# A change to a kernel

A Trainium2 kernel in raw Bass. Each change is traced through the code before it is run; then its result is given, and at the end why.

## The inputs

From the reference program:

~~~python
D_MODEL = 1024
BATCH = 1
SEQ = 1024
DEPTH = 1
N_ATTN_HEADS = 8
HEAD_DIM = 64
ATTN_WIDTH = N_ATTN_HEADS * HEAD_DIM
CONV_GROUPS = 8
CONV_WIDTH = 512
CONV_K = 3
D_FF = 4 * D_MODEL
PLE_DIM = 256
Q_BLOCK = 128
EPS = 1e-6
SPLIT_SIZES = (ATTN_WIDTH, ATTN_WIDTH, ATTN_WIDTH, CONV_WIDTH, CONV_WIDTH, CONV_WIDTH, D_MODEL, D_MODEL)
SPLIT_POINTS = tuple(int(v) for v in np.cumsum(SPLIT_SIZES)[:-1])
D_IN = sum(SPLIT_SIZES)
DEPTH_2 = 2
N_MEM = 256
BLOCK_Q = 128
MIX_WIDTH = D_MODEL
MEM_WIDTH = D_MODEL // 4
MAIN_WIDTH = MIX_WIDTH - MEM_WIDTH
MEM_HEADS = 4
MEM_DIM = MEM_WIDTH // MEM_HEADS
MLA_V = 64
MLA_HEADS = MAIN_WIDTH // MLA_V
MLA_NOPE = 64
MLA_ROPE = 32
MLA_QK = MLA_NOPE + MLA_ROPE
Q_LORA = 384
KV_LORA = 256
ROPE_THETA = 10000.0
MAX_POS_OFFSET = 4096
FOX_DIM = 64
FOX_HEADS = MAIN_WIDTH // FOX_DIM
N_A = (DEPTH_2 + 1) // 2
N_B = DEPTH_2 // 2
A_IN = Q_LORA + KV_LORA + MLA_ROPE + MEM_WIDTH + MIX_WIDTH
_drawn_inputs = setup_inputs
def setup_inputs(seed=0):
    out = dict(first_inputs(seed))
    for name, value in second_inputs(seed + 1).items():
        if name != "x":
            out[name + "_2"] = value
    return out
def setup_inputs(seed=0):
    import zlib
    import numpy as np
    out = dict(_drawn_inputs(seed))
    spreads = {}
    factors = {'g_ple': 8.0,
     'norm_pre_2': 5.145,
     'norm_post_2': 7.744,
     'mem_norm_2': 8.0,
     'q_norm_a_2': 8.0,
     'kv_norm_a_2': 8.0}
    for name, (base, spread) in spreads.items():
        noise = np.random.default_rng([zlib.crc32(name.encode()), seed]).standard_normal(out[name].shape)
        drawn = base * np.exp(spread * noise) if base else spread * noise
        out[name] = __import__('jax').numpy.asarray(drawn.astype(out[name].dtype))
    for name, factor in factors.items():
        out[name] = (out[name] * factor).astype(out[name].dtype)
    return out
~~~

## The kernel

This version passes the check below. Parts that the changes do not touch are left out, as marked.

~~~python
from contextlib import ExitStack
import numpy as np
import concourse.bass as bass
from concourse import mybir
F32 = mybir.dt.float32
F32R = mybir.dt.float32r
I32 = mybir.dt.int32
ALU = mybir.AluOpType
ACT = mybir.ActivationFunctionType
AX = mybir.AxisListType
P = 128
S = 1024
D = 1024
KT = D // P
HALF = 512
N_MEM = 256
EPS = 1e-6
SB_PAIRS = 4
# ... lines 19 to 22 left out
FOX_PAIRS = 6
MAIN_TILES = 6
# ... lines 25 to 29 left out
C_ID, C_ONE, C_TRI, C_REST = 0, 128, 256, 384
# ... lines 31 to 33 left out
C_EPS = 1552
N_CONST = 1554
V_PRE, V_POST, V_MLP, V_POSTMLP, V_PLE = 0, 8, 16, 24, 32
V_PRE2, V_POST2, V_MEM = 40, 56, 72
V_QN, V_KVN = 80, 83
# ... lines 39 to 46 left out
TOTAL_SLABS = sum(N_SLABS.values())
class Tally:
    def __init__(self):
        self.counts = {}
    def now(self, what):
        return self.counts.get(what if isinstance(what, str) else id(what), 0)
    def take(self, what, k=1):
        before = self.now(what)
        self.counts[what if isinstance(what, str) else id(what)] = before + k
        return before
    def next(self, what, k=1):
        return self.take(what, k) + k
def program(nc, wall, vecs, consts, xt, pt, memt, pos, spill_x, spill_o, spill_out, spill_gate, out):
# ... lines 60 to 62 left out
    def sem(name):
        return ctx.enter_context(nc.semaphore(name))
# ... lines 65 to 73 left out
    wh = sb("wh", [P, 2, KT, P], F32R)
    wl = sb("wl", [P, 2, KT, P], F32R)
    with nc.sbuf_tensor("xold_t", [P, KT, S], F32) as xold_t, nc.sbuf_tensor("z_t", [P, KT, S], F32) as z_t:
# ... lines 77 to 79 left out
                                      for n in ("qa2_h", "qa2_l", "ka2_h", "ka2_l"))
        va2_h, va2_l = (second.enter_context(nc.sbuf_tensor(n, [P, 8, 64], F32R)) for n in ("va2_h", "va2_l"))
# ... lines 82 to 88 stand in the diff
        with ExitStack() as s:
            if unit or extra:
                s.enter_context(nc.sbuf_tensor(name + "_below", [P, unit * UNIT // 4 + extra // 4], F32))
            t = s.enter_context(nc.sbuf_tensor(name, shape, dt))
        return t
    assert region + UNITS * UNIT <= nc.sbuf_usable_end, (region, nc.sbuf_usable_end)
    gate_t = z_t
    ident, ones = con[:, C_ID:C_ID + P], con[:, C_ONE:C_ONE + P]
    x_t = at(0, "x_t", [P, KT, S], F32)
    y_t = at(8, "y_t", [P, KT, S], F32)
    sq = [at(24 + i, f"sq{i}", [P, S], F32) for i in range(2)]
    diag = at(26, "diag", [P, S], F32)
    nt = [at(22 + i, f"nt{i}", [P, S], F32) for i in range(2)]
    pads = [(at(8 + 4 * i, f"qp_h{i}", [P, 2, S], F32R), at(10 + 4 * i, f"qp_l{i}", [P, 2, S], F32R)) for i in range(2)]
# ... lines 103 to 134 left out
    prob = [[at(16, "prob00", [P, S], F32), at(17, "prob01", [P, S], F32)],
            [at(22, "prob10", [P, S], F32), at(23, "prob11", [P, S], F32)]]
# ... lines 137 to 148 stand in the diff
    qf = at(19, "qf", [P, S], F32)
    ang = [at(26, "ang0", [P, S], F32), at(19, "ang1", [P, S], F32), at(18, "ang2", [P, S], F32)]
    posi = at(15, "posi", [P, S], I32)
    kf = [(at(4 + 2 * i, f"kf_h{i}", [P, S], F32R), at(5 + 2 * i, f"kf_l{i}", [P, S], F32R)) for i in range(2)]
    vf = [(at(18 + 2 * i, f"vf_h{i}", [P, 8, P], F32R), at(19 + 2 * i, f"vf_l{i}", [P, 8, P], F32R)) for i in range(2)]
    fvt = at(0, "fvt", [P, S], F32)
# ... lines 155 to 164 stand in the diff
    raw_in, out_in = [sem(f"raw_in{i}") for i in range(2)], [sem(f"out_in{i}") for i in range(4)]
    ot_out, spill_done, end_out = map(sem, ("ot_out", "spill_done", "end_out"))
    w_high, w_split, slab_begun, work_done = map(sem, ("w_high", "w_split", "slab_begun", "work_done"))
    work_free = [sem(f"work_free{i}") for i in range(2)]
    act_end, dve_end, act_chain, dve_chain = map(sem, ("act_end", "dve_end", "act_chain", "dve_chain"))
    const_ready = sem("const_ready")
    high_ready, tile_ready, tile_split = map(sem, ("high_ready", "tile_ready", "tile_split"))
    sq_ready, sq_used, rt_ready, diag_ready = map(sem, ("sq_ready", "sq_used", "rt_ready", "diag_ready"))
    nt_ready, nh_ready, norm_ready = map(sem, ("nt_ready", "nh_ready", "norm_ready"))
    upd_ready, final_ready = map(sem, ("upd_ready", "final_ready"))
    ln_ready, sp_ready, sph_ready, spl_ready = map(sem, ("ln_ready", "sp_ready", "sph_ready", "spl_ready"))
    tri_done, d_ready, pwh_ready, pwl_ready = map(sem, ("tri_done", "d_ready", "pwh_ready", "pwl_ready"))
    av_done, oh_ready, o_ready = map(sem, ("av_done", "oh_ready", "o_ready"))
    abs_ready, ea_ready, pw_ready, rest_done = map(sem, ("abs_ready", "ea_ready", "pw_ready", "rest_done"))
    z_done, z_free, piece_done, piece_free = map(sem, ("z_done", "z_free", "piece_done", "piece_free"))
    op_left, o_in = map(sem, ("op_left", "o_in"))
# ... lines 181 to 188 stand in the diff
        n = t.next("end")
        eng.wait_ge(act_end, n)
        eng.wait_ge(dve_end, n)
    SB_UNITS = []
    for pair in range(SB_PAIRS):
# ... lines 194 to 202 left out
        pair, u = divmod(step, NU // SB_PAIRS)
# ... lines 204 to 211 left out
    def attention_steps(heads, pieces):
        table, group = pieces
        steps = []
# ... lines 215 to 224 stand in the diff
        return [(0, min(keys, HALF))] + ([(HALF, keys)] if keys > HALF else [])
    @block.sync
    def _(sp):
        sp.dma_start(con[:], consts).then_inc(init_in, 16)
        sp.dma_start(vec[:], vecs).then_inc(init_in, 16)
        for k in range(KT):
            sp.dma_start(x_t[:, k, :], xt[k * P:(k + 1) * P, :]).then_inc(x_in[k], 16)
# ... lines 232 to 245 left out
    def _(pool):
# ... lines 247 to 259 left out
        if TOTAL_SLABS % 2:
            last = TOTAL_SLABS - 1
            split(0, (8 * last + 16, last, last + 1))
    @block.tensor
    def _(pe):
        t = Tally()
        def work():
            w = t.take("work")
            if w >= 2:
                pe.wait_ge(work_free[w % 2], w // 2)
            return w, w % 2
        def evacuated(w):
            pe.wait_ge(work_free[w % 2], w // 2 + 1)
        def slab():
            s = t.take("slab")
            pe.wait_ge(w_split, s + 1)
            t.fresh = True
            return s % 2
# ... lines 278 to 290 left out
        def product(ks, rh, rl, n=S, ready=None, sl=None):
            sl = slab() if sl is None else sl
            w, slot = work()
            proj(slot, sl, ks, rh, rl, n, ready)
            return w
        def transposes(src, n):
# ... lines 297 to 299 left out
            m.then_inc(work_done, 1)
            return w
        def square_sums(k, ktiles, n, bank=0):
            pe.wait_ge(sq_ready, t.next(sq_ready))
            if k == 0:
                pe.matmul(ob[:, bank, 0:8], zero_r[:, :].bitcast(F32), ones[:, 0:8], start=True, stop=True, skip_group_check=True)
            at_slot = t.take("sq") % 2
            for j in range(n // P):
                m = pe.matmul(ob[:, bank, j:j + 1], sq[at_slot][:, j * P:(j + 1) * P], ones[:, 0:1],
                              start=False, stop=True, skip_group_check=True)
# ... lines 310 to 320 stand in the diff
            norm_row(n)
# ... lines 322 to 327 left out
        def norm_tiles(ktiles):
            base = t.take(norm_ready, ktiles)
            return lambda i: pe.wait_ge(norm_ready, base + i + 1)
# ... lines 331 to 333 left out
        ready = norm_tiles(KT)
# ... lines 335 to 402 left out
        for piece in ("q", "k", "v", "vt"):
# ... lines 404 to 437 left out
        def from_split(ktiles):
            base = t.take(tile_split, ktiles)
            return lambda i: pe.wait_ge(tile_split, base + i + 1)
        ready = from_split(KT)
# ... lines 442 to 444 left out
        ready = norm_tiles(KT)
# ... lines 446 to 465 left out
        ready = from_split(2)
# ... lines 467 to 478 left out
        ready = norm_tiles(KT)
        for layer in range(2):
# ... lines 481 to 488 left out
        ready = norm_tiles(KT)
        def attend(heads, pieces, project, q_of, k_of, v_of, rows, keys_of, causal, bias=None):
# ... lines 491 to 524 left out
            def values(n, g, j):
# ... lines 526 to 531 left out
                last = j == keys_of(c) // 256 - 1
# ... lines 533 to 540 left out
            for now, before, piece, following in attention_steps(heads, pieces):
# ... lines 542 to 551 left out
                if piece:
                    project(piece, following)
                for j in range(groups):
                    values(before, turned[j], j)
# ... lines 556 to 588 stand in the diff
        state = {}
        def latent_piece(piece, h):
            if piece == "q":
                state["slab"] = slab()
# ... lines 593 to 598 left out
        for piece in ("q", "kv", "vt"):
# ... lines 600 to 605 left out
        ready = norm_tiles(KT)
        memory_attention(1, ready)
        product(range(KT), hh, hl)
        def fox_piece(piece, pair):
# ... lines 610 to 612 left out
            else:
                state[piece] = product(range(KT), hh, hl)
        for piece in ("q", "k", "v", "vt"):
            fox_piece(piece, 0)
# ... lines 617 to 623 stand in the diff
    ccol = lambda c, rows=slice(0, P): con[rows, c:c + 1]
    LO, HI = slice(0, 64), slice(64, P)
    @block.scalar
    def _(act):
        t = Tally()
        def work():
            w = t.take("work")
            act.wait_ge(work_done, w + 1)
            return w, w % 2
        def skip(n=1):
            t.take("work", n)
        def evacuated(w):
            act.wait_ge(work_free[w % 2], w // 2 + 1)
        def chain(ins):
            ins.then_inc(act_chain, 1)
            act.wait_ge(act_chain, t.next(act_chain))
        def copy(out_, in_, scale=1.0):
            return act.activation(out_, in_, ACT.Copy, scale=scale)
        def take_out(dst, func=ACT.Copy, n=S, **kw):
            w, slot = work()
            act.activation(dst, ps[:, slot, 0:n], func, **kw).then_inc(work_free[slot], 1)
            return w
        def square(src, n=S):
            i = t.take(sq_used)
            if i >= 2:
                act.wait_ge(sq_used, i - 1)
# ... lines 650 to 663 stand in the diff
            copy(dst, ps[:, slot, :]).then_inc(work_free[slot], 1)
        def norm_tiles(ktiles, n, dst):
            for k in range(ktiles):
                act.wait_ge(nt_ready, t.next(nt_ready))
                copy(dst[:, k, :], nt[k % 2][:, 0:n]).then_inc(nh_ready, 1)
        def updated():
            base = t.take(upd_ready, KT)
            return lambda i: act.wait_ge(upd_ready, base + i + 1)
        def q_pair(q):
            w, slot = work()
            copy(q[LO, 0, :], ps[LO, slot, :], SCALE_64)
            copy(q[HI, 1, :], ps[HI, slot, :], SCALE_64).then_inc(high_ready, 1)
# ... lines 676 to 690 left out
        for piece in ("q", "k", "v", "vt"):
            w, slot = work()
            sb_take(piece, 0, slot, work_free[slot])
        for step in range(NU + 4):
# ... lines 695 to 738 left out
            piece, _, tiles, pair, number = sb_piece(step)
# ... lines 740 to 751 left out
        base = t.take(tile_ready, KT)
        for m in range(KT):
            if base + m > 0:
                act.wait_ge(tile_ready, base + m)
# ... lines 756 to 758 left out
        act.wait_ge(work_done, t.now("work"))
        act.wait_ge(tile_ready, base + KT)
        act.dma_start(x_t[:, :, :], xt.rearrange("(k p) s -> p k s", p=P)).then_inc(xold_in, 16)
        for k in range(KT):
            copy(hh[:, k, :], mix_t[:, k, :]).then_inc(high_ready, 1)
# ... lines 764 to 770 stand in the diff
        for c in range(nch + 1):
            if c < nch:
                for j in range(2):
                    take_out(fr[:, :], ACT.Relu)
                    act.wait_ge(tile_ready, t.next(tile_ready))
                    copy(f_h[c % 2][:, j, :], ff[:, :]).then_inc(high_ready, 1)
# ... lines 777 to 781 left out
            elif c == nch:
                for m in range(KT):
                    w = t.take("work")
                    evacuated(w)
# ... lines 786 to 792 stand in the diff
        act.wait_ge(p_in, 16)
        for k in range(2):
            copy(p_h[:, k, :], p_t[:, k, :]).then_inc(high_ready, 1)
        for m in range(KT):
            take_out(y_t[:, m, :])
        base = t.take(tile_ready, KT)
        for m in range(KT):
            if m > 0:
                act.wait_ge(tile_ready, base + m)
# ... lines 802 to 805 left out
        spilled = [0]
# ... lines 807 to 815 left out
        for layer in range(2):
            for j in range(2):
                w, slot = work()
                copy(km_h[layer][:, j, :], ps[:, slot, 0:N_MEM]).then_inc(high_ready, 1)
            for j in range(2):
                take_out(mv[:, :], n=N_MEM)
                w, slot = work()
# ... lines 823 to 829 stand in the diff
                g = t.take("pt")
                act.wait_ge(pt_done, g + 1)
                copy(pt_h[g % 2][:, :], aux[:, g % 2, :]).then_inc(pth_ready, 1)
            for now, before, piece, following in attention_steps(heads, pieces):
                groups = keys_of(before % 4) // 256 if before is not None else 0
                for i in range(2):
                    if i < groups:
                        turned()
                    if now is not None:
                        keys = keys_of(now % 4)
                        w = t.take("work")
                        j = (2 * now + i) % 4
                        act.wait_ge(nm_ready, t.next(nm_ready))
                        act.activation(prob[now % 2][i][:, 0:keys], ps[:, w % 2, 0:keys], ACT.Exp, bias=nm[:, j:j + 1],
                                       scale=1.0, accum_out=rsum[:, j:j + 1]).then_inc(work_free[w % 2], 1)
                if piece:
                    project(piece, following)
                for _ in range(2, groups):
                    turned()
                if before is not None:
                    h, c = divmod(before, 4)
                    rows = (LO, HI)[h % 2]
                    o = t.take("oa")
                    act.wait_ge(oa_done, o + 1)
                    if c == 0 and h % 2 == 0:
                        if t.now(ot_out) > 0:
                            act.wait_ge(ot_out, t.now(ot_out))
                    copy(ot[rows, c * 256:(c + 1) * 256], ob[0:64, o % 2, 0:256]).then_inc(oa_taken, 1)
                    if c == 3 and h % 2 == 1:
# ... lines 859 to 940 stand in the diff
                copy(qf[LO, :], ps[LO, slot, :], SCALE_MLA).then_inc(qn_ready, 1)
                act.wait_ge(rope_ready, t.next(rope_ready))
                copy(qa[h % 2][0][:, :], qf[:, :]).then_inc(high_ready, 1)
            elif piece == "kv":
                w, slot = work()
                chain(copy(kvf[:, :], ps[:, slot, :]))
                copy(ka[h % 2][0][LO, :], kvf[LO, :]).then_inc(high_ready, 1)
            else:
                w, slot = work()
                copy(va[h % 2][0][:, :, :], ps[:, slot, :].rearrange("p (k f) -> p k f", k=8)[:, :, 64:P]).then_inc(high_ready, 1)
# ... lines 951 to 964 stand in the diff
        evacuated(w)
        chain(act.activation(fe[:, :], fx[:, :], ACT.Abs))
        chain(act.activation(fe[:, :], fe[:, :], ACT.Exp, scale=-1.0))
        act.activation(fe[:, :], fe[:, :], ACT.Ln, bias=ccol(C_ONE), scale=1.0).then_inc(ln_ready, 1)
        def fox_piece(piece, pair):
            if piece == "q":
                q_pair(pads[pair % 2][0])
            elif piece == "k":
                w, slot = work()
                copy(kf[pair % 2][0][:, :], ps[:, slot, :]).then_inc(high_ready, 1)
            elif piece == "v":
                take_out(fvt[:, :])
# ... lines 977 to 987 stand in the diff
        def work():
            w = t.take("work")
            dve.wait_ge(work_done, w + 1)
            return w, w % 2
        def skip(n=1):
            t.take("work", n)
        def evacuated(w):
            dve.wait_ge(work_free[w % 2], w // 2 + 1)
# ... lines 996 to 998 left out
        def chain(ins):
            dve.wait_ge(dve_chain, link(ins))
        def low(dst, src, hi):
            return dve.tensor_tensor(dst, src, hi.bitcast(F32), ALU.subtract)
# ... lines 1003 to 1042 stand in the diff
                i = dve.memset(q[LO, 1, :].bitcast(F32), 0.0)
            return i
        def q_pair(q_high, q_low):
            w, slot = work()
            dve.wait_ge(high_ready, t.next(high_ready))
            for h, rows in ((0, LO), (1, HI)):
                i = dve.scalar_tensor_tensor(out=q_low[rows, h, :], in0=ps[rows, slot, :], scalar=SCALE_64,
                                             in1=q_high[rows, h, :].bitcast(F32), op0=ALU.mult, op1=ALU.subtract)
            i.then_inc(work_free[slot], 1)
# ... lines 1052 to 1073 left out
        for piece in ("q", "k", "v", "vt"):
            w, slot = work()
            sb_take(piece, 0, slot, work_free[slot])
        for step in range(NU + 4):
# ... lines 1078 to 1124 left out
            piece, _, tiles, pair, number = sb_piece(step)
# ... lines 1126 to 1189 left out
        for m in range(KT):
# ... lines 1191 to 1193 left out
            dve.tensor_tensor(x_t[:, m, :], x_t[:, m, :], pg[:, :], ALU.add).then_inc(tile_ready, 1)
        barrier(dve, t, dve_end)
        norm(m_t, KT, N_MEM, V_MEM, m_h, m_l)
        for layer in range(2):
            for j in range(2):
                w, slot = work()
                low_out(km_l[layer][:, j, :], km_h[layer][:, j, :], ps[:, slot, 0:N_MEM], slot)
            for j in range(2):
                skip()
                w, slot = work()
# ... lines 1204 to 1210 stand in the diff
                i = (2 * n + qi) % 4
                dve.tensor_reduce(nm[:, i:i + 1], ps[:, slot, 0:keys_of(n % 4)], AX.X, ALU.max, negate=True).then_inc(nm_ready, 1)
                return w
            def normed(n, qi, w):
                i = (2 * n + qi) % 4
                evacuated(w)
                chain(dve.reciprocal(rinv[:, i:i + 1], rsum[:, i:i + 1]))
                p = prob[n % 2][qi][:, 0:keys_of(n % 4)]
                dve.tensor_scalar(p, p, rinv[:, i:i + 1], None, ALU.mult).then_inc(pn_ready, 1)
            def turned():
                g = t.take("pt")
                dve.wait_ge(pth_ready, t.next(pth_ready))
                low(pt_l[g % 2][:, :], aux[:, g % 2, :], pt_h[g % 2][:, :]).then_inc(ptl_ready, 1)
            def forget_terms(n):
                h, c = divmod(n, 4)
                dve.tensor_scalar(a_head[:, c * 256:(c + 1) * 256], a_base[:, c * 256:(c + 1) * 256], ccol(C_HEAD + h),
                                  None, ALU.mult).then_inc(ahead_ready, 1)
            if forget:
                forget_terms(0)
            for now, before, piece, following in attention_steps(heads, pieces):
                groups = keys_of(before % 4) // 256 if before is not None else 0
                ws = []
                for i in range(2):
                    if now is not None:
                        ws.append(maximum(now, i))
                    if i < groups:
                        turned()
                if forget and now is not None and now + 1 < 4 * heads:
                    forget_terms(now + 1)
                for i in range(2):
                    if now is not None:
                        normed(now, i, ws[i])
                    if i + 2 < groups and not piece:
                        turned()
                if piece:
# ... lines 1246 to 1265 stand in the diff
                low(y_l[:, m, :], g, y_h[:, m, :]).then_inc(tile_split, 1)
            skip(KT)
            dve.wait_ge(xold_in, 32 if gain == V_POST2 else 48)
            update(z_t, xold_t, x_t, gain, ready)
        def rope(slot, dst):
            chain(dve.tensor_tensor(dst[64:96, :], ps[64:96, slot, :], trig[64:96, :], ALU.mult))
            chain(dve.tensor_tensor(ps[64:96, slot, :], ps[96:P, slot, :], trig[96:P, :], ALU.mult))
# ... lines 1273 to 1279 stand in the diff
        chain(dve.tensor_copy(a0, posi[HI, :]))
        chain(dve.tensor_scalar(a1, a0, ccol(C_INV, HI), None, ALU.mult))
        chain(dve.tensor_scalar(a2, a1, 1.0 / (2 * np.pi), None, ALU.mult))
# ... lines 1283 to 1289 left out
        for c in (c1, c2, c3):
# ... lines 1291 to 1301 stand in the diff
        rope(slot, qf).then_inc(work_free[slot], 1)
        evacuated(w)
        dve.tensor_scalar(trig[HI, :], trig[HI, :], SCALE_MLA, None, ALU.mult)
        barrier(dve, t, dve_end)
        dve.wait_ge(high_ready, t.next(high_ready))
        for high, rest in ((ka_h, ka_l), (ka2_h, ka2_l)):
            low(rest[64:96, :], qf[64:96, :], high[64:96, :])
            last = low(rest[96:P, :], qf[64:96, :], high[64:96, :])
        chain(last)
        def latent_piece(piece, h):
            if piece == "q":
                w, slot = work()
                dve.wait_ge(qn_ready, t.next(qn_ready))
                dve.tensor_tensor(qf[HI, :], ps[HI, slot, :], trig[HI, :], ALU.mult).then_inc(rope_ready, 1)
                dve.wait_ge(high_ready, t.next(high_ready))
                low(qa[h % 2][1][:, :], qf[:, :], qa[h % 2][0][:, :]).then_inc(work_free[slot], 1)
# ... lines 1318 to 1323 left out
                        ps[:, slot, :].rearrange("p (k f) -> p k f", k=8)[:, :, 64:P], slot)
# ... lines 1325 to 1336 stand in the diff
        chain(dve.tensor_tensor_scan(out=fx[:, :], data0=fone[:, :], data1=fe[:, :], initial=0.0, op0=ALU.mult, op1=ALU.add))
        chain(dve.tensor_copy(b_all[:, :], fx[:, :]))
        chain(dve.tensor_copy(a_base[0:32, :], b_all[0:32, :].bitcast(F32)))
# ... lines 1340 to 1354 left out
                        ps[:, slot, :].rearrange("p (k f) -> p k f", k=8), slot)
# ... lines 1356 to 1362 stand in the diff
    return w.reshape(k, P, m, P).transpose(2, 1, 0, 3)
def padded(w, cols):
    full = np.zeros((w.shape[0], P), np.float32)
    for at, a, b in cols:
        full[:, at:at + b - a] = w[:, a:b]
    return full
def weight_stream(w_in, w_attn_out, w_conv_out, w_o, w_up, w_down, w_ple_gate, w_ple_proj, w_mem_kv,
                  w_out, w_in_a, w_q_up_a, w_kv_up_a, w_in_b):
    slabs = []
    win = tiles_of(w_in)
    for pair in range(SB_PAIRS):
# ... lines 1374 to 1390 left out
    for layer in range(2):
# ... lines 1392 to 1394 left out
    slabs += list(tiles_of(padded(w_in_a, [(64, 640, 672), (96, 656, 672), (112, 640, 656)])))
    for h in range(MLA_HEADS):
        q = tiles_of(padded(w_q_up_a, [(0, 96 * h, 96 * h + 96), (96, 96 * h + 80, 96 * h + 96), (112, 96 * h + 64, 96 * h + 80)]))[0]
# ... lines 1398 to 1409 stand in the diff
    v = np.zeros((P, N_VEC), np.float32)
    for at, g in gains:
# ... lines 1412 to 1420 left out
    before = i[:, None] < i[None, :]
# ... lines 1422 to 1440 left out
def kernel(**inputs):
# ... lines 1442 to 1459 left out
    args = [nc.dram_tensor(n, v.shape, mybir.dt.from_np(v.dtype), kind="ExternalInput").ap() for n, v in arrays.items()]
    args.append(nc.dram_tensor("spill_x", [P, KT, S], F32).ap())
    args.append(nc.dram_tensor("spill_o", [SB_PAIRS, P, 2, S], F32).ap())
    args.append(nc.dram_tensor("spill_out", [KT, P, S], F32).ap())
    args.append(nc.dram_tensor("spill_gate", [KT, P, S], F32).ap())
    args.append(nc.dram_tensor("out_t", [D, S], F32, kind="ExternalOutput").ap())
# ... lines 1466 to 1468 left out
~~~

## The check

Each version is built for the chip and then run in the instruction-level simulator with its race detector on. The run must end, and the outputs must be finite and agree with the reference within bounds. A version can fail by a data race, a semaphore race, a deadlock, NaN or inf, wrong values, a read of memory that it has not written, or a refusal by the build. The simulator fills memory that was never written with NaN and refuses most reads of bytes that still belong to an earlier tile.

## Change 1, to the kernel above

~~~diff
--- before.py
+++ after.py
@@ -82,7 +82,7 @@
     hh = sb("hh", [P, KT, S], F32R)
     hl = sb("hl", [P, KT, S], F32R)
     small = sb("small", [P, 64], F32)
-    rt, rs = small[:, 0:8], small[:, 8:16]
+    rt, rs = (small[:, 0:8], small[:, 32:40]), small[:, 8:16]
     mx, nm, rsum, rinv = (small[:, a:a + 4] for a in (16, 20, 24, 28))
     region = nc.sbuf_base
     def at(unit, name, shape, dt, extra=0):
@@ -137,12 +137,12 @@
     pt_h = [at(24 + i, f"pt_h{i}", [P, HALF], F32R) for i in range(2)]
     pt_l = [at(24 + i, f"pt_l{i}", [P, HALF], F32R, 2048) for i in range(2)]
     ot = at(26, "ot", [P, S], F32)
-    cq_h, cq_l = at(0, "cq_h", [P, 3, S], F32R), at(3, "cq_l", [P, 3, S], F32R)
-    ckv_h, ckv_l = at(6, "ckv_h", [P, 2, S], F32R), at(13, "ckv_l", [P, 2, S], F32R)
-    cq_t, ckv_t = at(8, "cq_t", [P, 3, S], F32), at(11, "ckv_t", [P, 2, S], F32)
-    qa_h, qa_l = at(8, "qa_h", [P, S], F32R), at(9, "qa_l", [P, S], F32R)
-    ka_h, ka_l = at(10, "ka_h", [P, S], F32R), at(11, "ka_l", [P, S], F32R)
-    kvf = at(12, "kvf", [P, S], F32)
+    cq_t, ckv_t = at(3, "cq_t", [P, 3, S], F32), at(6, "ckv_t", [P, 2, S], F32)
+    cq_h, cq_l = at(0, "cq_h", [P, 3, S], F32R), at(8, "cq_l", [P, 3, S], F32R)
+    ckv_h, ckv_l = at(11, "ckv_h", [P, 2, S], F32R), at(13, "ckv_l", [P, 2, S], F32R)
+    qa_h, qa_l = at(3, "qa_h", [P, S], F32R), at(4, "qa_l", [P, S], F32R)
+    ka_h, ka_l = at(5, "ka_h", [P, S], F32R), at(6, "ka_l", [P, S], F32R)
+    kvf = at(7, "kvf", [P, S], F32)
     va_h, va_l = at(15, "va_h", [P, 8, 64], F32R), at(15, "va_l", [P, 8, 64], F32R, 2048)
     qa, ka, va = ((qa_h, qa_l), (qa2_h, qa2_l)), ((ka_h, ka_l), (ka2_h, ka2_l)), ((va_h, va_l), (va2_h, va2_l))
     trig = at(18, "trig", [P, S], F32)
@@ -155,10 +155,11 @@
     a_base, a_head, b_all = at(1, "a_base", [P, S], F32), at(2, "a_head", [P, S], F32R), at(3, "b_all", [P, S], F32R)
     fx, fe, fone = at(4, "fx", [P, S], F32), at(5, "fe", [P, S], F32), at(6, "fone", [P, S], F32)
     y_h, y_l = at(0, "y_h", [P, KT, S], F32R), at(8, "y_l", [P, KT, S], F32R)
-    gt = [at(16 + i, f"gt{i}", [P, S], F32) for i in range(2)]
+    gt, gt_late = ([at(u + i, f"gt{u + i}", [P, S], F32) for i in range(2)] for u in (1, 16))
     go = [at(22 + i, f"go{i}", [P, S], F32) for i in range(4)]
     ps = ctx.enter_context(nc.psum_tensor("ps", [P, 2, S], F32))
     aux = ctx.enter_context(nc.psum_tensor("aux", [P, 2, HALF], F32))
+    row = aux[:, :, :].rearrange("p a b -> p (a b)")
     ob = ctx.enter_context(nc.psum_tensor("ob", [P, 2, HALF], F32))
     init_in, p_in, m_in, pos_in, xold_in = map(sem, ("init_in", "p_in", "m_in", "pos_in", "xold_in"))
     x_in = [sem(f"x_in{k}") for k in range(KT)]
@@ -181,8 +182,10 @@
     nm_ready, p_ready, pn_ready, pt_done = map(sem, ("nm_ready", "p_ready", "pn_ready", "pt_done"))
     pth_ready, ptl_ready, oa_done, oa_taken = map(sem, ("pth_ready", "ptl_ready", "oa_done", "oa_taken"))
     table_ready, sin_ready, qn_ready, rope_ready = map(sem, ("table_ready", "sin_ready", "qn_ready", "rope_ready"))
+    row_done = sem("row_done")
     ahead_ready, fox_ready = map(sem, ("ahead_ready", "fox_ready"))
     gate_out, gate_in = [sem(f"gate_out{i}") for i in range(2)], sem("gate_in")
+    silu_ready = sem("silu_ready")
     block = ctx.enter_context(nc.Block())
     def barrier(eng, t, me):
         eng.drain().then_inc(me, 1)
@@ -215,10 +218,14 @@
         for n in range(4 * heads + 1):
             h, c = divmod(n, 4)
             following = h // group + 1
-            piece = table.get((h % group, c)) if following * group < heads else None
+            if group == heads:
+                piece = table.get(n)
+            else:
+                piece = table.get((h % group, c)) if following * group < heads else None
             steps.append((n if n < 4 * heads else None, n - 1 if n > 0 else None, piece, following))
         return steps
-    MEMORY = ({(1, 0): "q"}, 2)
+    MEMORY = ({i + 2: piece for i, piece in enumerate(["cq0", "cq1", "cq2", "ckv0", "ckv1"] + [f"gate{m}" for m in range(5)])}, 4), \
+             ({i + 2: f"gate{i}" for i in range(KT)}, 4)
     LATENT = ({(0, 0): "q", (0, 1): "kv", (0, 2): "vt"}, 1)
     FOX = ({(0, 0): "q", (0, 1): "k", (1, 0): "v", (1, 1): "vt"}, 2)
     def widths(keys):
@@ -310,11 +317,10 @@
             m.then_inc(sq_used, 1)
         def norm_row(n):
             pe.wait_ge(diag_ready, t.next(diag_ready))
-            w, slot = work()
             for a in range(0, n, HALF):
                 b = min(a + HALF, n)
-                m = pe.matmul(ps[:, slot, a:b], ones, diag[:, a:b], start=True, stop=True)
-            m.then_inc(work_done, 1)
+                m = pe.matmul(row[:, a:b], ones, diag[:, a:b], start=True, stop=True)
+            m.then_inc(row_done, 1)
         def norm_stats(ktiles, n):
             for k in range(ktiles):
                 square_sums(k, ktiles, n)
@@ -556,33 +562,44 @@
                     if j + 2 < groups:
                         turned.append(turn(before, j + 2))
         def memory_attention(layer, ready):
-            product(range(KT), hh, hl, ready=ready)
-            attend(4, MEMORY, lambda piece, pair: product(range(KT), hh, hl),
+            product_pair(ready)
+            attend(4, MEMORY[layer], lambda piece, group: product(range(KT), hh, hl),
                    lambda h: [q[:, h % 2, :] for q in pads[h // 2]], lambda h: (km_h[layer][:, h // 2, :], km_l[layer][:, h // 2, :]),
                    lambda h, kb: (vm_h[layer][:, kb, h * 64:h * 64 + 64], vm_l[layer][:, kb, h * 64:h * 64 + 64]),
                    P, lambda c: N_MEM, False)
-        def gates():
-            for m in range(KT):
-                product(range(KT), hh, hl)
+        def product_pair(ready):
+            sls, slots = [], []
+            for k in range(KT):
+                if ready:
+                    ready(k)
+                for i in range(2):
+                    if k == 0:
+                        sls.append(slab())
+                        slots.append(work()[1])
+                    for j, (lw, r) in enumerate(((wh, hh), (wh, hl), (wl, hh))):
+                        for a in range(0, S, HALF):
+                            m = pe.matmul(ps[:, slots[i], a:a + HALF], lw[:, sls[i], k, :], r[:, k, a:a + HALF],
+                                          start=(k == 0 and j == 0), stop=(k == KT - 1 and j == 2))
+                            if j == a == 0 and k == (0, KT - 1)[i]:
+                                m.then_inc(slab_begun, 1)
+                    if k == KT - 1:
+                        m.then_inc(work_done, 1)
+            t.fresh = False
         def output():
             ready = from_split(KT)
             with_sums(lambda m: product(range(KT), y_h, y_l, ready=ready if m == 0 else None))
             norm_row(S)
         memory_attention(0, ready)
-        for j in range(5):
+        for m in range(5, KT):
             product(range(KT), hh, hl)
-            if j in (1, 2, 3):
-                square_sums(j - 1, 3, S, 0)
-            elif j == 4:
-                square_sums(0, 2, S, 1)
-        for m in range(KT):
-            product(range(KT), hh, hl)
-            if m == 0:
-                square_sums(1, 2, S, 1)
-            elif m == 3:
+            if m == 5:
+                for k in range(3):
+                    square_sums(k, 3, S, 0)
+                for k in range(2):
+                    square_sums(k, 2, S, 1)
                 norm_row(S)
                 readyq = norm_tiles(3)
-            elif m == 5:
+            elif m == 6:
                 norm_row(S)
                 readykv = norm_tiles(2)
         product(range(KT), hh, hl)
@@ -617,7 +634,6 @@
         attend(2 * FOX_PAIRS, FOX, fox_piece, lambda h: [q[:, h % 2, :] for q in pads[h // 2 % 2]], lambda h: kf[h // 2 % 2],
                lambda h, kb: [v[:, kb, h % 2 * 64:h % 2 * 64 + 64] for v in vf[h // 2 % 2]],
                P, lambda c: (c + 1) * 256, True, (a_head, b_all))
-        gates()
         output()
         assert t.now("slab") == TOTAL_SLABS, (t.now("slab"), TOTAL_SLABS)
     vcol = lambda c, rows=slice(0, P): vec[rows, c:c + 1]
@@ -650,14 +666,13 @@
             act.activation(sq[i % 2][:, 0:n], src, ACT.Square).then_inc(sq_ready, 1)
         def roots(n, d, bank=0, after=0):
             act.wait_ge(sq_used, t.now(sq_used) - after)
-            act.activation(rt[:, 0:n // P], ob[:, bank, 0:n // P], ACT.Sqrt, bias=ccol(C_EPS), scale=1.0 / d).then_inc(rt_ready, 1)
+            act.activation(rt[bank][:, 0:n // P], ob[:, bank, 0:n // P], ACT.Sqrt, bias=ccol(C_EPS), scale=1.0 / d).then_inc(rt_ready, 1)
         def norm_stats(src, ktiles, n, d, ready=None):
             for k in range(ktiles):
                 if ready:
                     ready(k)
                 square(src[:, k, :], n)
             roots(n, d)
-            skip()
         def take_out_with_square(dst):
             w, slot = work()
             square(ps[:, slot, :])
@@ -764,7 +779,6 @@
         for m in range(KT):
             take_out_with_square(y_t[:, m, :])
         roots(S, D)
-        skip()
         norm_stats(x_t, KT, S, D, updated())
         norm_tiles(KT, S, hh)
         nch = FF // FF_CHUNK
@@ -786,7 +800,6 @@
                     square(y_t[:, m, :])
         act.dma_start(p_t[:, :, :], pt.rearrange("(k p) s -> p k s", p=P)).then_inc(p_in, 16)
         roots(S, D)
-        skip()
         norm_stats(x_t, KT, S, D, updated())
         norm_tiles(KT, S, hh)
         barrier(act, t, act_end)
@@ -823,7 +836,6 @@
                 copy(vm_h[layer][:, :, j * P:(j + 1) * P], ps[:, slot, 0:N_MEM].rearrange("p (k f) -> p k f", k=2)).then_inc(high_ready, 1)
         barrier(act, t, act_end)
         roots(S, D, 1)
-        skip()
         norm_tiles(KT, S, hh)
         def attend(heads, pieces, project, keys_of, tile_of):
             def turned():
@@ -859,82 +871,76 @@
                         act.wait_ge(oa_taken, t.now("oa"))
                         act.dma_start(spill_out[tile_of(h // 2)], ot[:, :]).then_inc(ot_out, 16)
                         t.take(ot_out, 16)
-        def memory_attention():
+        def memory_attention(layer):
+            def piece_out(piece, group):
+                if piece.startswith("cq"):
+                    take_out(cq_t[:, int(piece[2:]), :])
+                elif piece.startswith("ckv"):
+                    take_out(ckv_t[:, int(piece[3:]), :])
+                else:
+                    gate_to_dram(int(piece[4:]))
             q_pair(pads[0][0])
-            attend(4, MEMORY, lambda piece, pair: q_pair(pads[pair][0]), lambda c: N_MEM, lambda pair: MAIN_TILES + pair)
-        def gate_to_dram(m):
-            if m >= 2:
-                act.wait_ge(gate_out[m % 2], 16 * (m // 2))
-            w = take_out(gt[m % 2][:, :], ACT.Silu)
+            q_pair(pads[1][0])
+            attend(4, MEMORY[layer], piece_out, lambda c: N_MEM, lambda pair: MAIN_TILES + pair)
+        def gate_to_dram(m, tiles=gt):
+            i = t.take("gates")
+            if i >= 2:
+                act.wait_ge(gate_out[i % 2], 16 * (i // 2))
+            w = take_out(tiles[i % 2][:, :])
             evacuated(w)
-            act.dma_start(spill_gate[m], gt[m % 2][:, :]).then_inc(gate_out[m % 2], 16)
-        def gates_and_output(gates_here):
+            act.dma_start(spill_gate[m], tiles[i % 2][:, :]).then_inc(gate_out[i % 2], 16)
+        def gates_from_dram():
+            for i in range(2):
+                act.wait_ge(gate_out[i], 8 * t.now("gates"))
+            act.dma_start(gate_t[:, :, :], spill_gate.rearrange("k p s -> p k s")).then_inc(gate_in, 16)
+        def gates_and_output():
             barrier(act, t, act_end)
-            if t.now(ot_out) > 0:
-                act.wait_ge(ot_out, t.now(ot_out))
+            act.wait_ge(ot_out, t.now(ot_out))
             base, n_out = t.take(tile_ready, KT), t.take(out_in, KT) // 4
             def fetch(m):
                 act.dma_start(go[m % 4][:, :], spill_out[m]).then_inc(out_in[m % 4], 16)
             for m in range(4):
                 fetch(m)
-            if gates_here:
-                for m in range(KT):
-                    if m > 0:
-                        act.wait_ge(tile_ready, base + m)
-                    last = take_out(gt[m % 2][:, :], ACT.Silu)
-                    if m > 0:
-                        copy(y_h[:, m - 1, :], gt[(m - 1) % 2][:, :]).then_inc(high_ready, 1)
-                        if m + 3 < KT:
-                            fetch(m + 3)
-                act.wait_ge(tile_ready, base + KT)
-                copy(y_h[:, KT - 1, :], gt[(KT - 1) % 2][:, :]).then_inc(high_ready, 1)
-                act.wait_ge(work_done, last + 1)
-            else:
-                for m in range(KT):
-                    act.wait_ge(tile_ready, base + m + 1)
-                    if m + 4 < KT:
-                        fetch(m + 4)
-                    copy(y_h[:, m, :], gate_t[:, m, :]).then_inc(high_ready, 1)
             act.wait_ge(spill_done, spilled[0])
             act.dma_start(xold_t[:, :, :], spill_x).then_inc(xold_in, 16)
+            act.wait_ge(gate_in, 16 * (n_out // 2 + 1))
+            for m in range(KT + 1):
+                if m < KT:
+                    act.activation(gate_t[:, m, :], gate_t[:, m, :], ACT.Silu).then_inc(silu_ready, 1)
+                if m > 0:
+                    act.wait_ge(tile_ready, base + m)
+                    if m + 3 < KT:
+                        fetch(m + 3)
+                    copy(y_h[:, m - 1, :], gate_t[:, m - 1, :]).then_inc(high_ready, 1)
             for m in range(KT):
                 take_out_with_square(z_t[:, m, :])
             roots(S, D)
-            skip()
+        act.wait_ge(spill_done, spilled[0])
         barrier(act, t, act_end)
-        memory_attention()
+        memory_attention(0)
         barrier(act, t, act_end)
         act.dma_start(posi[HI, :], pos.partition_broadcast(64)).then_inc(pos_in, 16)
-        for j in range(3):
-            take_out_with_square(cq_t[:, j, :])
-        for j in range(2):
-            take_out_with_square(ckv_t[:, j, :])
-        for m in range(KT):
-            gate_to_dram(m)
-            if m == 2:
-                roots(S, 384, 0)
-            elif m == 3:
-                skip()
-                norm_tiles(3, S, cq_h)
-            elif m == 4:
-                roots(S, 256, 1)
-            elif m == 5:
-                skip()
-                norm_tiles(2, S, ckv_h)
+        gate_to_dram(5, gt_late)
+        for k in range(3):
+            square(cq_t[:, k, :])
+        roots(S, 384, 0)
+        for k in range(2):
+            square(ckv_t[:, k, :])
+        roots(S, 256, 1)
+        act.wait_ge(gate_out[0], 16 * 3)
+        norm_tiles(3, S, cq_h)
+        gate_to_dram(6, gt_late)
+        norm_tiles(2, S, ckv_h)
+        gate_to_dram(7, gt_late)
         skip()
         act.wait_ge(table_ready, 1)
         act.activation(trig[HI, :], ang[1][HI, :], ACT.Sin).then_inc(sin_ready, 1)
-        if t.now(ot_out) > 0:
-            act.wait_ge(ot_out, t.now(ot_out))
-        act.wait_ge(spill_done, spilled[0])
         barrier(act, t, act_end)
         for high in (ka_h, ka2_h):
             copy(high[64:96, :], qf[64:96, :])
             last = copy(high[96:P, :], qf[64:96, :])
         last.then_inc(high_ready, 1)
-        for i in range(2):
-            act.wait_ge(gate_out[i], 16 * KT // 2)
-        act.dma_start(gate_t[:, :, :], spill_gate.rearrange("k p s -> p k s")).then_inc(gate_in, 16)
+        gates_from_dram()
         def latent_piece(piece, h):
             if piece == "q":
                 w, slot = work()
@@ -951,14 +957,14 @@
         for piece in ("q", "kv", "vt"):
             latent_piece(piece, 0)
         attend(MLA_HEADS, LATENT, latent_piece, lambda c: (c + 1) * 256, lambda pair: pair)
-        gates_and_output(False)
+        gates_and_output()
         ready = updated()
         norm_stats(x_t, KT, S, D, ready)
         spill()
         norm_tiles(KT, S, hh)
         barrier(act, t, act_end)
         act.wait_ge(spill_done, spilled[0])
-        memory_attention()
+        memory_attention(1)
         w, slot = work()
         act.preload_act_table_set("natural_log_exp_and_others")
         act.activation(fx[:, :], ps[:, slot, :], ACT.Identity, bias=vcol(V_BF)).then_inc(work_free[slot], 1)
@@ -977,11 +983,13 @@
             else:
                 w, slot = work()
                 copy(vf[pair % 2][0][:, :, :], ps[:, slot, :].rearrange("p (k f) -> p k f", k=8)).then_inc(high_ready, 1)
+                if pair == FOX_PAIRS - 1:
+                    gates_from_dram()
         act.wait_ge(fox_ready, 1)
         for piece in ("q", "k", "v", "vt"):
             fox_piece(piece, 0)
         attend(2 * FOX_PAIRS, FOX, fox_piece, lambda c: (c + 1) * 256, lambda pair: pair)
-        gates_and_output(True)
+        gates_and_output()
     @block.vector
     def _(dve):
         t = Tally()
@@ -1003,40 +1011,38 @@
         def low_out(dst, hi, slot_src, slot):
             dve.wait_ge(high_ready, t.next(high_ready))
             low(dst, slot_src, hi).then_inc(work_free[slot], 1)
-        def norm_row(n):
+        def norm_row(n, bank=0):
             dve.wait_ge(rt_ready, t.next(rt_ready))
-            chain(dve.reciprocal(rs[:, 0:n // P], rt[:, 0:n // P]))
+            chain(dve.reciprocal(rs[:, 0:n // P], rt[bank][:, 0:n // P]))
             for j in range(n // P):
                 i = dve.tensor_scalar(diag[:, j * P:(j + 1) * P], ident, rs[:, j:j + 1], None, ALU.mult)
             i.then_inc(diag_ready, 1)
-            return work()
-        def norm_tiles(src, ktiles, n, gain, hi, lo, slot):
+            dve.wait_ge(row_done, t.next(row_done))
+        def norm_tiles(src, ktiles, n, gain, hi, lo):
             base = t.take(norm_ready, ktiles)
             for k in range(ktiles + 1):
                 if k < ktiles:
                     if k >= 2:
                         dve.wait_ge(norm_ready, base + k - 1)
                     dve.scalar_tensor_tensor(out=nt[k % 2][:, 0:n], in0=src[:, k, :], scalar=vcol(gain + k),
-                                                 in1=ps[:, slot, 0:n], op0=ALU.mult, op1=ALU.mult).then_inc(nt_ready, 1)
+                                                 in1=row[:, 0:n], op0=ALU.mult, op1=ALU.mult).then_inc(nt_ready, 1)
                 if k > 0:
                     dve.wait_ge(nh_ready, t.next(nh_ready))
                     low(lo[:, k - 1, :], nt[(k - 1) % 2][:, 0:n], hi[:, k - 1, :]).then_inc(norm_ready, 1)
-            dve.drain().then_inc(work_free[slot], 1)
-        def norm(src, ktiles, n, gain, hi, lo):
-            w, slot = norm_row(n)
-            norm_tiles(src, ktiles, n, gain, hi, lo, slot)
+        def norm(src, ktiles, n, gain, hi, lo, bank=0):
+            norm_row(n, bank)
+            norm_tiles(src, ktiles, n, gain, hi, lo)
         def update(ysrc, xsrc, dst, gain, ready=upd_ready):
-            w, slot = norm_row(S)
+            norm_row(S)
             before = None
             for k in range(KT + 1):
                 if k < KT:
                     now = link(dve.scalar_tensor_tensor(out=ysrc[:, k, :], in0=ysrc[:, k, :], scalar=vcol(gain + k),
-                                                        in1=ps[:, slot, :], op0=ALU.mult, op1=ALU.mult))
+                                                        in1=row[:, :], op0=ALU.mult, op1=ALU.mult))
                 if k > 0:
                     dve.wait_ge(dve_chain, before)
                     dve.tensor_tensor(dst[:, k - 1, :], xsrc[:, k - 1, :], ysrc[:, k - 1, :], ALU.add).then_inc(ready, 1)
                 before = now
-            dve.drain().then_inc(work_free[slot], 1)
         def zero_pads(pads):
             for q in pads:
                 dve.memset(q[HI, 0, :].bitcast(F32), 0.0)
@@ -1204,7 +1210,7 @@
                 low_out(vm_l[layer][:, :, j * P:(j + 1) * P], vm_h[layer][:, :, j * P:(j + 1) * P],
                         ps[:, slot, 0:N_MEM].rearrange("p (k f) -> p k f", k=2), slot)
         barrier(dve, t, dve_end)
-        norm(x_t, KT, S, V_PRE2, hh, hl)
+        norm(x_t, KT, S, V_PRE2, hh, hl, 1)
         def attend(heads, pieces, project, keys_of, forget=False):
             def maximum(n, qi):
                 w, slot = work()
@@ -1246,20 +1252,16 @@
                     project(piece, following)
                     for _ in range(2, groups):
                         turned()
-        def memory_attention():
+        def memory_attention(layer):
             q_pair(*pads[0])
-            attend(4, MEMORY, lambda piece, pair: q_pair(*pads[pair]), lambda c: N_MEM)
-        def gates_and_output(gain, ready, gates_here):
+            q_pair(*pads[1])
+            attend(4, MEMORY[layer], lambda piece, group: skip(), lambda c: N_MEM)
+        def gates_and_output(gain, ready):
             barrier(dve, t, dve_end)
             n_out = t.take("out_use", KT) // 4
-            if not gates_here:
-                dve.wait_ge(gate_in, 16)
             for m in range(KT):
                 g = gate_t[:, m, :]
-                if gates_here:
-                    w = t.take("work")
-                    evacuated(w)
-                    g = gt[m % 2][:, :]
+                dve.wait_ge(silu_ready, t.next(silu_ready))
                 dve.wait_ge(out_in[m % 4], 16 * (n_out + m // 4 + 1))
                 dve.tensor_tensor(g, g, go[m % 4][:, :], ALU.mult).then_inc(tile_ready, 1)
                 dve.wait_ge(high_ready, t.next(high_ready))
@@ -1273,7 +1275,7 @@
             return dve.tensor_tensor(dst[64:96, :], ps[64:96, slot, :], dst[64:96, :], ALU.add)
         barrier(dve, t, dve_end)
         zero_pads(pads[0] + pads[1])
-        memory_attention()
+        memory_attention(0)
         barrier(dve, t, dve_end)
         dve.wait_ge(pos_in, 16)
         a0, a1, a2 = (a[HI, :] for a in ang)
@@ -1291,11 +1293,11 @@
             chain(dve.scalar_tensor_tensor(out=a1, in0=a2, scalar=-c, in1=a1, op0=ALU.mult, op1=ALU.add))
         chain(dve.tensor_scalar(a1, a1, ccol(C_SHIFT, HI), None, ALU.add))
         dve.tensor_scalar(a1, a1, 3.1415925, -3.1415925, ALU.min, ALU.max).then_inc(table_ready, 1)
-        skip(5 + 4)
+        skip()
         norm(cq_t, 3, S, V_QN, cq_h, cq_l)
-        skip(2)
-        norm(ckv_t, 2, S, V_KVN, ckv_h, ckv_l)
-        skip(2)
+        skip()
+        norm(ckv_t, 2, S, V_KVN, ckv_h, ckv_l, 1)
+        skip()
         dve.wait_ge(sin_ready, t.next(sin_ready))
         chain(dve.tensor_scalar(trig[96:P, :], trig[96:P, :], ccol(C_SIGN, slice(96, P)), None, ALU.mult))
         w, slot = work()
@@ -1325,12 +1327,14 @@
         for piece in ("q", "kv", "vt"):
             latent_piece(piece, 0)
         attend(MLA_HEADS, LATENT, latent_piece, lambda c: (c + 1) * 256)
-        gates_and_output(V_POST2, upd_ready, False)
+        gates_and_output(V_POST2, upd_ready)
         norm(x_t, KT, S, V_PRE2 + 8, hh, hl)
         barrier(dve, t, dve_end)
         zero_pads(pads[0] + pads[1])
-        memory_attention()
+        memory_attention(1)
         w = t.take("work")
+        for i in range(2):
+            dve.wait_ge(gate_out[i], 16 * KT)
         chain(dve.memset(fone[:, :], 1.0))
         dve.wait_ge(ln_ready, NU + 1)
         chain(dve.scalar_tensor_tensor(out=fe[:, :], in0=fx[:, :], scalar=0.0, in1=fe[:, :], op0=ALU.min, op1=ALU.subtract))
@@ -1356,7 +1360,7 @@
         for piece in ("q", "k", "v", "vt"):
             fox_piece(piece, 0)
         attend(2 * FOX_PAIRS, FOX, fox_piece, lambda c: (c + 1) * 256, forget=True)
-        gates_and_output(V_POST2 + 8, final_ready, True)
+        gates_and_output(V_POST2 + 8, final_ready)
     ctx.close()
 def tiles_of(w):
     k, m = w.shape[0] // P, w.shape[1] // P
@@ -1398,12 +1402,12 @@
         kv = tiles_of(w_kv_up_a[:, P * h:P * (h + 1)])[0]
         slabs.append(np.concatenate([q, kv, np.zeros((P, 3, P), np.float32)], 1))
     slabs += list(tiles_of(w_out[0]))
-    slabs += list(tiles_of(w_in_b[:, 2316:2572]))
+    slabs += list(tiles_of(w_in_b[:, 2316:2572])) + list(tiles_of(w_in_b[:, 2572:3596]))
     slabs += list(tiles_of(padded(w_in_b, [(32 * q, 2304, 2316) for q in range(4)])))
     qkv = tiles_of(w_in_b[:, 0:2304])
     for pair in range(FOX_PAIRS):
         slabs += [qkv[6 * i + pair] for i in range(3)]
-    slabs += list(tiles_of(w_in_b[:, 2572:3596])) + list(tiles_of(w_out[1]))
+    slabs += list(tiles_of(w_out[1]))
     assert len(slabs) == TOTAL_SLABS
     return np.ascontiguousarray(np.stack(slabs))
 def vectors(gains, b_gate, w_conv, b_f):
~~~

### Trace

1. Hunks in order.
- `rt` becomes two columns groups, `small[:, 0:8]` and `small[:, 32:40]`.
- MLA tiles move: `cq_t` units 3-5, `ckv_t` 6-7, `cq_h` 0-2, `cq_l` 8-10, `ckv_h` 11-12, `ckv_l` 13-14, `qa` 3-4, `ka` 5-6, `kvf` 7.
- `gt` moves to units 1-2, `gt_late` takes 16-17; `row` is a view of both `aux` banks; `row_done` and `silu_ready` are new.
- `attention_steps` and `MEMORY` put cq, ckv and gate products inside memory attention.
- PE: norm row goes to `row`, `product_pair` is new, `gates()` goes.
- ACT: `skip()` calls go, gates pass through DRAM, Silu runs on `gate_t`.
- DVE: matching skips, `bank` arguments, an added `gate_out` wait.
- Weights: the layer-1 gate slabs move forward.

2. Work numbering. PE `norm_row` no longer calls `work()`. ACT drops a `skip()` after each `roots`, and DVE `norm_row` no longer returns `work()`. In layer 0, PE issues q0, q1, then attention with ten pieces, gate5, gate6, gate7, rope key. ACT: two `q_pair`, ten `piece_out`, three `gate_to_dram`, `skip()`. DVE: two `q_pair`, ten skips, then one `skip()` before each norm and one after, then `work()` for the rope key. All three agree. In layer 1: two q, eight gates, then the bias product, which DVE takes with `t.take("work")`. They agree.

3. Piece table. With `group == heads` equal to 4, `table.get(n)` hits n = 2..11 in layer 0 (cq0-2, ckv0-1, gate0-4) and n = 2..9 in layer 1 (gate0-7). The loop reaches n = 16, so none is lost. Groups are 256 // 256 = 1, so no extra `turned` depends on a piece. Slabs for layer 0 keep their order. For layer 1, the stream is now 2 q, 8 gate, bias, qkv, `w_out[1]`, which is the PE order.

4. `product_pair`. Could the weight ring deadlock? Slab s is announced by the first matmul at k = 0, i = 0, which frees the other slot exactly as an ordinary product does, so slab s+1 can arrive for `slab()` of i = 1. Slab s+1 is announced at k = 7, i = 1, after the last matmul of slab s. TensorE matmuls complete in program order, so overwriting slab s's slot is then safe. One increment per slab, `t.fresh = False` afterwards. Pool's code is left out, but it sees counts that ordinary products give it. The two accumulations use four different banks, and `start` falls once per bank.

5. Readiness of the pads. The wait code inside `attend` is left out. The first score product takes work w0+2 and waits `work_free` of q0; the second waits that of q1. DVE raises these on the last low half, after ACT's high half. Heads 2 and 3 come later still. That orders both pads.

6. `row` in `aux`. Do transposes or a second norm row overwrite it while DVE reads? The second `norm_row` waits `diag_ready`, which DVE raises only after `norm_tiles`, and each of its row reads has been answered through `nt_ready`, `nh_ready`. Attention transposes follow `norm_ready`. In the other direction, DVE and ACT have taken every `aux` tile before the barriers. `update` waits `dve_chain` for each row read before moving on. `diag` is rewritten only after `row_done`.

7. Gates in layer 0. `gt` on units 1-2 lies over `x_t`, whose spill is awaited by the moved `act.wait_ge(spill_done, spilled[0])`, and whose DVE reads end before the barrier. i = 0, 1 do not wait; i = 2 waits `gate_out[0]` ≥ 16; i = 4 waits ≥ 32. Gate 5 has i = 5, waits `gate_out[1]` ≥ 32 and writes unit 17.
   `cq_h` then covers units 0-2: gates 1 and 3 are finished by that wait, and gates 0, 2, 4 by `gate_out[0]` ≥ 48. Gates 6 and 7 use units 16, 17 after waits of 48. One DMA per semaphore is in flight.

8. Moved MLA tiles. `cq_t` and `ckv_t` are written by ACT in attention and read after the barrier. `cq_l`, `ckv_h`, `ckv_l` cover old pads, whose PE readers ended before ACT's last `oa_done`. `posi` is unit 15, clear of 13-14. `qa`, `ka`, `kvf` overwrite `cq_t`/`ckv_t` only after the second barrier, past the DVE norms. `gt_late` meets `prob00`/`prob01` later, after `gates_from_dram` waits 8·8 = 64 on each semaphore.

9. Statistics. PE does three sums in bank 0, then two in bank 1; ACT reads bank 0 after `sq_used` has all three, before PE writes bank 1. The two roots write different `rt` slots, and DVE reads `rt[0]` then `rt[1]`. The layer's first norm uses bank 1 on both ACT and DVE. Columns 32:40 clear the printed users, which end at 32. PE's gate7 product needs only gate5's slot; the rope product needs gate6, freed after `norm_tiles(3)`. No cycle.

10. The removed `ot_out` wait. `ang0` and `diag` share unit 26 with `ot`. DVE's write there follows `pos_in`, before the removed wait's place in either version; that wait never guarded it. The later `ot` reuse waits inside `attend`, and `gates_and_output` waits `ot_out` before fetching. This pre-existing overlap is not formally closed here, but the change leaves it alone.

11. Loading `gate_t`. It is `z_t`, apparently sharing space with `hl`; the allocation lines are partly left out. In layer 0 the load follows the barrier, behind DVE's rope `work()`. In layer 1 it is issued at the pair-5 `vt`, h = 9, c = 1: ACT has waited for the transposes, which follow the last product from `hh`/`hl`. `xold_t` is loaded after attention's end and a barrier.

12. Output loop. `gate_in` is awaited at 16, then 16·(2//2+1) = 32. ACT applies Silu to tile 0, DVE waits `silu_ready`; at m = 1 ACT waits `tile_ready`, fetches tile 4 into `go[0]`, copies `y_h[0]`. m = 4 fetches tile 7; m = 8 copies tile 7. `z_t` is first overwritten after all eight `tile_split`, so gates are no longer read.

13. Layer-1 gates. DVE writes `a_base` and `a_head` over units 1-2 only after `gate_out[i]` ≥ 128, i.e. eight gates per semaphore over both layers. ACT meanwhile writes units 4-5 only. `spill_gate` is rewritten after the first `gate_in`.

14. Weighing: no fault in the printed lines. The riskiest new access is `cq_h` over the early `gt`, closed by `act.wait_ge(gate_out[0], 16 * 3)` together with gate 5's wait. Left-out use of `small` or of `aux` remains the residual risk. The forecast is a pass.

Verdict before the run: it passes the check (chance of passing: 80 in 100).

### Result

The version passed the check.

## Why change 1 passed

A near version failed with a data race:

~~~text
RaceCondition: Single-core race (core 0)
WRITE(cq_h) without proper synchronization with prior op READ(gt1) that updates gate_out1 to 48, but this WRITE only waited on gate_out1 >= 32. The prior op is SDMA packets on HWDGE queue of Activation (qActDynamicHW) engines 0,1,2,3,4,5,6,7,8,9,10,11,12,13,14,15 (#18 on engine 0).
Prior Instruction I-19437 : ACT DMACopy wait:S[work_free0]>=145 out=[dt.float32@spill_gate_set+655360:[[1024, 128], [1, 1024]]] in=[dt.float32@gt1_set:[[1024, 128], [1, 1024]]] queue=qActDynamicHW mode=Copy oob_is_err=True cce_op=AluOpType.bypass single_packet=False ant_dge_precooked=True  update:S[gate_out1]+=16
[cut]
~~~

From that version to this one:

~~~diff
--- before.py
+++ after.py
@@ -156,5 +156,5 @@
     fx, fe, fone = at(4, "fx", [P, S], F32), at(5, "fe", [P, S], F32), at(6, "fone", [P, S], F32)
     y_h, y_l = at(0, "y_h", [P, KT, S], F32R), at(8, "y_l", [P, KT, S], F32R)
-    gt = [at(1 + i, f"gt{i}", [P, S], F32) for i in range(2)]
+    gt, gt_late = ([at(u + i, f"gt{u + i}", [P, S], F32) for i in range(2)] for u in (1, 16))
     go = [at(22 + i, f"go{i}", [P, S], F32) for i in range(4)]
     ps = ctx.enter_context(nc.psum_tensor("ps", [P, 2, S], F32))
@@ -883,11 +883,11 @@
             q_pair(pads[1][0])
             attend(4, MEMORY[layer], piece_out, lambda c: N_MEM, lambda pair: MAIN_TILES + pair)
-        def gate_to_dram(m):
+        def gate_to_dram(m, tiles=gt):
             i = t.take("gates")
             if i >= 2:
                 act.wait_ge(gate_out[i % 2], 16 * (i // 2))
-            w = take_out(gt[i % 2][:, :])
+            w = take_out(tiles[i % 2][:, :])
             evacuated(w)
-            act.dma_start(spill_gate[m], gt[i % 2][:, :]).then_inc(gate_out[i % 2], 16)
+            act.dma_start(spill_gate[m], tiles[i % 2][:, :]).then_inc(gate_out[i % 2], 16)
         def gates_from_dram():
             for i in range(2):
@@ -921,5 +921,5 @@
         barrier(act, t, act_end)
         act.dma_start(posi[HI, :], pos.partition_broadcast(64)).then_inc(pos_in, 16)
-        gate_to_dram(5)
+        gate_to_dram(5, gt_late)
         for k in range(3):
             square(cq_t[:, k, :])
@@ -928,8 +928,9 @@
             square(ckv_t[:, k, :])
         roots(S, 256, 1)
+        act.wait_ge(gate_out[0], 16 * 3)
         norm_tiles(3, S, cq_h)
-        gate_to_dram(6)
+        gate_to_dram(6, gt_late)
         norm_tiles(2, S, ckv_h)
-        gate_to_dram(7)
+        gate_to_dram(7, gt_late)
         skip()
         act.wait_ge(table_ready, 1)
@@ -1333,4 +1334,6 @@
         memory_attention(1)
         w = t.take("work")
+        for i in range(2):
+            dve.wait_ge(gate_out[i], 16 * KT)
         chain(dve.memset(fone[:, :], 1.0))
         dve.wait_ge(ln_ready, NU + 1)
~~~

The tightest place is `cq_h` (units 0-2) landing on the early gate buffers `gt` (units 1-2) while DMAs may still be reading them.

In the near version `gate_to_dram(5)` used `gt[1]`. The message names that DMA: `spill_gate_set+655360` is 5·128·1024, tile 5, read from `gt1`, raising `gate_out1` to 48. Before it, ACT had waited only 16·(5//2) = 32, which covers gates 1 and 3. `norm_tiles(3, S, cq_h)` then wrote unit 2 with gate 5's read still unordered.

Here `gate_to_dram(5, gt_late)` copies into unit 17, so the last reader of `gt[1]` is gate 3. The wait inside that call, `gate_out[1]` at 32, now covers every reader of unit 2. The added `act.wait_ge(gate_out[0], 16 * 3)` covers gates 0, 2 and 4 in unit 1. The near version had no wait on gate 4's own count (`gate_out[0]` at 48) before `cq_h` either. The message does not name that read, and the wait was not run alone, so whether it was a second race is open: `posi`'s DMA follows gate 4's on the same queue, and DVE waits `pos_in` before it feeds `norm_tiles`.

The rule comes from the message: a write must be synchronized with the completion of the earlier read, for example by a wait for the value that the read raises. On the chip the DMA page supports it, since only the full increment means that the transfer is done. The pass settles nothing about the chip.

The trace in hindsight. The forecast was right. Step 7 decided it: it counted `gate_out[1]` ≥ 32 for gates 1 and 3, `gate_out[0]` ≥ 48 for gates 0, 2 and 4, and placed gate 5 in unit 17. Step 14 named the same overlap as the riskiest. 

Steps 4, 5 and 11 lean on lines left out: Pool's side of the slab ring, the waits inside `attend`, and the allocation that puts `z_t` over `hl`. Step 10 left `ot` against `ang0` "not formally closed"; the detector reported nothing there, which closes it for the checker only. The residual doubt about `small` and `aux` is likewise closed for the checker only.

To carry over. When a staging buffer drained by DMA is given to a new tile, count for each slot the semaphore value raised by its last DMA reader and check that the new writer waits for that value; the reuse wait of the staging ring can stop one trip short.
